# A change to a kernel

A Trainium2 kernel in Tile. Each change is traced through the code before it is run; then its result is given, and at the end why.

## The inputs

From the reference program:

~~~python
D_MODEL = 1024
BATCH = 1
SEQ = 256
DEPTH = 2
PLE_DIM = 256
NSA_HEADS = 8
NSA_HEAD_DIM = 64
NSA_GROUPS = 2
NSA_Q_PER_GROUP = NSA_HEADS // NSA_GROUPS
CMP_BLOCK = 32
CMP_STRIDE = 16
CMP_HIDDEN = 4 * NSA_HEAD_DIM
SLC_BLOCK = 64
N_SELECT = 16
WINDOW = 512
Q_BLOCK = 128
RET_HEADS = 4
RET_HEAD_DIM = 128
RET_CHUNK = 128
ROPE_BASE = 10000.0
D_FF = 4 * D_MODEL
EPS = 1e-6
MASK_VALUE = -1e30
FORCE_SCORE = 1e4
NSA_Q_W = NSA_HEADS * NSA_HEAD_DIM
NSA_KV_W = NSA_GROUPS * NSA_HEAD_DIM
NSA_GATE_W = 3 * NSA_HEADS
RET_W = RET_HEADS * RET_HEAD_DIM
IN_SPLITS = (NSA_Q_W, NSA_KV_W, NSA_KV_W, NSA_KV_W, NSA_KV_W, NSA_KV_W, NSA_KV_W, NSA_GATE_W,
             RET_W, RET_W, RET_W, RET_W, D_MODEL, D_MODEL)
D_IN = sum(IN_SPLITS)
HEAD_DIM = 64
MIX_WIDTH = D_MODEL
SB_WIDTH = MIX_WIDTH // 2
SB_HEADS = SB_WIDTH // HEAD_DIM
SSM_WIDTH = MIX_WIDTH - SB_WIDTH
SSM_GROUP = 16
SSM_GROUPS = SSM_WIDTH // SSM_GROUP
SSM_STATE = 64
DSA_HEADS = MIX_WIDTH // HEAD_DIM
def setup_inputs(seed=0):
    out = dict(first_inputs(seed))
    for name, value in second_inputs(seed + 1).items():
        if name != "x":
            out[name + "_2"] = value
    return out
def setup_inputs(seed=0):
    import zlib
    import numpy as np
    out = dict(_drawn_inputs(seed))
    spreads = {}
    factors = {'nsa_q_norm': 3.943,
     'nsa_k_norm': 3.636,
     'cmp_pos_k': 6.391,
     'cmp_pos_v': 2.844,
     'norm_ple': 3.099,
     'ssm_log_dt_2': 45.424,
     'ssm_lam_re_2': 64.0,
     'ssm_lam_im_2': 41.56,
     'ssm_b_re_2': 58.056,
     'ssm_b_im_2': 51.784,
     'ssm_c_re_2': 50.904,
     'ssm_c_im_2': 56.312,
     'ssm_b_glu_2': 53.031}
    for name, (base, spread) in spreads.items():
        noise = np.random.default_rng([zlib.crc32(name.encode()), seed]).standard_normal(out[name].shape)
        drawn = base * np.exp(spread * noise) if base else spread * noise
        out[name] = __import__('jax').numpy.asarray(drawn.astype(out[name].dtype))
    for name, factor in factors.items():
        out[name] = (out[name] * factor).astype(out[name].dtype)
    return out
~~~

## The kernel

This version passes the check below. Parts that the changes do not touch are left out, as marked.

~~~python
import math
from contextlib import ExitStack
import concourse.bass as bass
import concourse.tile as tile
from concourse import mybir
from concourse._compat import with_exitstack
F32 = mybir.dt.float32
F32R = mybir.dt.float32r
BF16 = mybir.dt.bfloat16
AF = mybir.ActivationFunctionType
ALU = mybir.AluOpType
AX = mybir.AxisListType.X
# ... lines 13 to 18 left out
def _units():
# ... lines 20 to 22 left out
    def put(key, *parts):
        u[key] = parts
# ... lines 25 to 28 left out
    for i in range(2):
        def nat(tag, name, cols, i=i):
            for h in range(2):
                put((tag, i, h), (name, i, ar(512) + 512 * h, cols))
# ... lines 33 to 35 left out
        for c in range(8):
            put(("w1", i, c), ("cmp_w1_k", i, ar(256) + 256 * c, ar(256)),
                ("cmp_w1_v", i, ar(256) + 256 * c, ar(256)))
        put(("w2", i), ("cmp_w2_k", i, ar(256), np.concatenate([ar(64), ar(64)])),
# ... lines 40 to 43 left out
        for c in range(4):
            put(("ma", i, c), ("w_in", i, ar(1024), ar(3352 + 256 * c, 3608 + 256 * c)))
        for c in range(4):
            put(("mb", i, c), ("w_in", i, ar(1024), ar(4376 + 256 * c, 4632 + 256 * c)))
        orows = np.concatenate([ar(64) + (g * 4 + j) * 64 for j in range(4) for g in range(2)])
        for c in range(4):
            put(("up", i, c), ("w_up_nsa", i, orows, ar(256) + 256 * c), ("w_up_ret", i, ar(512), ar(256) + 256 * c))
        for c in range(4):
            put(("out", i, c), ("w_out", i, ar(256) + 256 * c, ar(1024)))
        for c in range(16):
            put(("f1", i, c), ("w_ff1", i, ar(1024), ar(256) + 256 * c))
            put(("f2", i, c), ("w_ff2", i, ar(256) + 256 * c, ar(1024)))
        put(("ple", i), ("w_ple", i, ar(256), ar(1024)))
        for c in range(4):
            put(("pg", i, c), ("w_ple_gate", i, ar(1024), ar(256) + 256 * c))
    for c in range(2):
        put(("su", c), ("sb_ssm_w_in_2", 0, ar(1024), ar(1536 + 256 * c, 1792 + 256 * c)))
    for c in range(2):
        put(("sq", c), ("sb_ssm_w_in_2", 0, ar(1024), ar(256) + 256 * c))
    for c in range(2):
        put(("sk", c), ("sb_ssm_w_in_2", 0, ar(1024), ar(512 + 256 * c, 768 + 256 * c)))
    for c in range(2):
        put(("sv", c), ("sb_ssm_w_in_2", 0, ar(512) + 512 * c, ar(1024, 1536)))
    put(("glu",), ("ssm_w_glu_2", 0, ar(512), ar(512)))
    for r in range(2):
        for c in range(2):
            put(("so", r, c), ("sb_ssm_w_out_2", 0, ar(512) + 512 * r, ar(512) + 512 * c))
    for c in range(16):
        put(("f1", 2, c), ("mlp_w1_2", 0, ar(1024), ar(256) + 256 * c))
        put(("f2", 2, c), ("mlp_w2_2", 0, ar(256) + 256 * c, ar(1024)))
    put(("dqi",), ("dsa_w_in_2", 0, ar(1024), ar(1536, 1792)))
    put(("dki",), ("dsa_w_in_2", 0, ar(1024), np.tile(ar(1792, 1824), 4)))
    vw = np.concatenate([ar(1280, 1536), ar(1824, 1832)])
    for c in range(2):
        put(("dv", c), ("dsa_w_in_2", 0, ar(512) + 512 * c, vw))
    put(("dk",), ("dsa_w_in_2", 0, ar(1024), ar(1024, 1280)))
    pairs = [(2 * G + e) * 4 + r for G in range(2) for r in range(4) for e in range(2)]
    dq = np.concatenate([ar(64) + 64 * h for h in pairs])
    for c in range(4):
        put(("dq", c), ("dsa_w_in_2", 0, ar(1024), dq[256 * c:256 * c + 256]))
    for r in range(2):
        for c in range(2):
            put(("do", r, c), ("dsa_w_out_2", 0, dq[512 * r:512 * r + 512], ar(512) + 512 * c))
    for c in range(16):
        put(("f1", 3, c), ("mlp_w1_2", 1, ar(1024), ar(256) + 256 * c))
        put(("f2", 3, c), ("mlp_w2_2", 1, ar(256) + 256 * c, ar(1024)))
# ... lines 90 to 202 left out
def _sequence():
# ... lines 204 to 214 left out
    seq += [("su", 0), ("su", 1), ("sk", 0), ("sq", 0), ("sk", 1), ("sq", 1), ("sv", 0), ("sv", 1)]
# ... lines 216 to 225 left out
class _Env:
    BUFS = {"raw": 5, "hi": 5, "lo": 5, "ah": 8, "al": 8, "b8": 5, "b4": 7, "b2": 14, "b1": 7, "sm": 24, "s16": 32,
# ... lines 228 to 230 left out
    def __init__(self, ctx, tc, ws):
# ... lines 232 to 234 left out
        self.ps = {k: ctx.enter_context(tc.tile_pool(name="ps" + k, bufs=4, space=PSUM)) for k in "aw"}
        self.table, _ = _offsets()
# ... lines 237 to 242 left out
        self.after = ()
    def t(self, tag, shape, dt=F32):
        if tag not in self.pools:
            self.pools[tag] = self.ctx.enter_context(
                self.tc.tile_pool(name="p_" + tag, bufs=self.BUFS.get(tag, 1)))
        self.n += 1
        return self.pools[tag].tile(shape, dt, tag=tag, name=f"{tag}_{self.n}")
    def bank(self, kind="w"):
        self.n += 1
        return self.ps[kind].tile([128, 512], F32, tag="ps" + kind, name=f"ps{kind}_{self.n}")
# ... lines 253 to 257 left out
    def add(self, gen, after=()):
# ... lines 259 to 266 left out
        while any(g is item[0] for item in self.side for g in gens):
# ... lines 268 to 271 left out
    def run(self, gen):
        for _ in gen:
            self.step()
# ... lines 275 to 297 left out
    def _split(self, key):
        his, los = [], []
        for n, w in enumerate(self.raws.pop(key)):
            hi = self.t("hi", list(w.shape), F32R)
            lo = self.t("lo", list(w.shape), F32R)
            self.nc.scalar.activation(out=hi, in_=w, func=AF.Copy)
# ... lines 304 to 311 left out
    def warm(self, n, after=()):
        ps = self.bank().rearrange("p (a b) -> p a b", a=2)
        ones = self.ones.bitcast(BF16)
        with self.behind(after):
            for _ in range(n):
# ... lines 317 to 322 left out
    def natural(self, keys, act, ncol, emit, kind="a", between=lambda n: None):
        ah, al = act
        outs = [self.bank(kind) for _ in range(2)]
# ... lines 326 to 337 left out
        for T in range(2):
            emit(T, outs[T])
        yield
    def transposed(self, key, act, emit, kind="a", rows=None, piece=4):
        ah, al = act
        hi, lo = self.get(key) if rows is None else rows
        nkt, ncol = len(hi), hi[0].shape[-1]
        for b in range(0, ncol // 128, 2):
            bank = self.bank(kind).rearrange("p (n t) -> p n t", n=2)
            for k in range(nkt):
                for n in range(b, min(b + 2, ncol // 128)):
                    c = slice(128 * n, 128 * n + 128)
                    self.mm3(bank[:, n - b], hi[k][:, c], lo[k][:, c], ah[k], al[k], k == 0 and n == b, k == nkt - 1,
                             shared=True)
                if k % piece == piece - 1 and k < nkt - 1:
                    yield
            emit(b // 2, bank)
            yield
# ... lines 356 to 368 left out
def _hilo(e, hi, lo, src):
    return (e.nc.scalar.activation(out=hi, in_=src, func=AF.Copy),
            e.nc.vector.tensor_tensor(out=lo, in0=src, in1=hi.bitcast(F32), op=ALU.subtract))
class _Act:
    def __init__(self, e):
        self.e = e
        self.hi, self.lo = [], []
    def add(self, srcs, gains=None):
# ... lines 377 to 381 left out
        else:
            for k in range(2):
                g = gains[:, k:k + 1]
                a = e.nc.scalar.activation(out=h[:, k], in_=srcs[:, k], func=AF.Copy, scale=g)
# ... lines 386 to 393 left out
class _Norm(_Act):
# ... lines 395 to 398 left out
    def slice(self, xT, c):
        self.add(xT[:, 2 * c:2 * c + 2], self.g[:, 2 * c:2 * c + 2])
        if c == 0:
            self.e.after = self.last
        self.square(xT, c)
# ... lines 404 to 417 left out
    def stats(self, kind="w", prior=None, wait=1):
        e, K = self.e, self.K
        V, A, PE = e.nc.vector, e.nc.scalar, e.nc.tensor
        for _ in range(wait):
            yield
        ps = e.bank(kind)
# ... lines 424 to 441 left out
        ps = e.bank(kind)
# ... lines 443 to 445 left out
        A.activation(out=rb, in_=ps[:, :256], func=AF.Copy)
        self.rb = rb
@with_exitstack
def kernel_body(ctx: ExitStack, tc: tile.TileContext, x: bass.AP, p: bass.AP, prm1: bass.AP,
# ... lines 450 to 453 left out
    V, A, G, PE = nc.vector, nc.scalar, nc.gpsimd, nc.tensor
    def view(t, spec, base=0):
        table, _ = _cols(spec)
# ... lines 457 to 466 left out
    xT = e.t("b8", [128, 8, 256])
# ... lines 468 to 503 left out
    for i in range(2):
# ... lines 505 to 537 left out
        acc = [e.bank("a").rearrange("p (n t) -> p n t", n=2) for _ in range(4)]
        emb = []
        def load_emb(i=i):
            pt = e.t("b2", [128, 2, 256])
            nc.sync.dma_start(out=pt, in_=p[i])
            emb.extend(e.t("b2", [128, 2, 256], F32R) for _ in range(2))
# ... lines 544 to 554 left out
        def embed(*cs):
            for c in cs:
                rows = [[w[:, 256 * c:256 * c + 256] for w in ws] for ws in emb_rows]
                e.run(e.transposed(None, emb_act, lambda _, bank: pp.append(bank), kind="w", rows=rows))
# ... lines 559 to 579 left out
        for c in range(4):
            e.run(e.transposed(("pg", i, c), norm.pair, lambda _, bank: pend.append(bank)))
# ... lines 582 to 592 left out
def _pause(n):
    for _ in range(n):
# ... lines 595 to 609 left out
def _stack(e, dst, s, ps):
    for g in range(2):
        h = slice(64 * g, 64 * g + 64)
        r = slice(64 - 64 * g, 128 - 64 * g)
        e.nc.scalar.activation(out=dst[h, g, s], in_=ps[h], func=AF.Copy)
# ... lines 615 to 621 left out
        ps = e.bank().rearrange("p (h t) -> p h t", h=2)
# ... lines 623 to 629 left out
def _mixer1(e, K, P, i, norm, load_tables):
    nc = e.nc
    V, A, G, PE = nc.vector, nc.scalar, nc.gpsimd, nc.tensor
# ... lines 633 to 637 left out
        A.activation(out=dst, in_=bank[:, :n], func=AF.Identity, scale=norm.rc[:, T:T + 1])
    gates = e.t("gt", [128, 2, 24])
    zdup = e.t("b4", [128, 2, 4, 2, 64])
# ... lines 641 to 644 left out
        A.activation(out=gates[:, T], in_=bank[:, 256:280], func=AF.Identity, scale=norm.rc[:, T:T + 1])
    def side_kcvc():
        A.activation(out=gates, in_=gates, func=AF.Tanh, scale=0.5)
        V.tensor_scalar(out=gates, in0=gates, scalar1=0.5, scalar2=0.5, op0=ALU.mult, op1=ALU.add)
        kt2 = e.t("b8", [128, 4, 272])
        zbT = e.t("b4", [128, 16, 2, 2, 16])
        D["zbT"] = zbT
        yield
        for T in range(2):
# ... lines 654 to 657 left out
            if T == 0:
                A.activation(out=kt2[64:128, :, 0:127], in_=ps[64:128, :, 1:128], func=AF.Copy)
            else:
                A.activation(out=kt2[64:128, :, 127:255], in_=ps[64:128], func=AF.Copy)
# ... lines 662 to 674 left out
    kvn = e.t("b4", [128, 2, 512])
    kd = e.t("b4", [128, 2, 2, 256], F32R)
    kl = e.t("b2", [128, 2, 256], F32R)
    gqk = e.t("gqk", [128, 1])
    V.tensor_tensor(out=gqk, in0=P["gq"], in1=P["gk"], op=ALU.mult)
    def side_ksw():
# ... lines 681 to 686 left out
        V.tensor_scalar(out=rk, in0=rk, scalar1=1.0 / 64, scalar2=1e-6, op0=ALU.mult, op1=ALU.add)
# ... lines 688 to 696 left out
        ps = e.bank().rearrange("p (b t) -> p b t", b=2)
# ... lines 698 to 700 left out
        for g in range(2):
            h = slice(64 * g, 64 * g + 64)
            for r in (g, 1 - g):
                A.activation(out=kd[64 * r:64 * r + 64, g], in_=ps[h], func=AF.Copy, scale=gqk[h])
            V.scalar_tensor_tensor(out=kl[h], in0=ps[h], scalar=gqk[h], in1=kd[h, g].bitcast(F32),
                                   op0=ALU.mult, op1=ALU.subtract)
    zq = e.t("b4", [128, 2, 512])
    qd = e.t("b8", [128, 2, 4, 256], F32R)
# ... lines 709 to 715 left out
        V.tensor_scalar(out=rq8, in0=rq8, scalar1=1.0 / 64, scalar2=1e-6, op0=ALU.mult, op1=ALU.add)
        rpow(rq8)
        V.tensor_scalar(out=nrq8, in0=rq8, scalar1=-0.125, scalar2=None, op0=ALU.mult)
        V.tensor_scalar(out=rq8, in0=rq8, scalar1=0.125, scalar2=None, op0=ALU.mult)
        yield from _transpose4(e, K, lambda T: zq[:, T], qd, lambda d, s, ps: _stack(e, d, s, ps))
    D = {}
    e.run(e.natural([("kcvc", i, 0), ("kcvc", i, 1)], act, 280, lambda T, b: D.setdefault("kcvc", []).append(b)))
# ... lines 723 to 725 left out
    for T in range(2):
        put_kcvc(T, D["kcvc"][T])
# ... lines 728 to 733 left out
    e.run(e.natural([("ksw", i, 0), ("ksw", i, 1)], act, 512, lambda T, b: evac(kvn[:, T], b, 512, T)))
    s2 = side_ksw()
    e.add(s2)
    e.run(e.natural([("q", i, 0), ("q", i, 1)], act, 512, lambda T, b: evac(zq[:, T], b, 512, T)))
# ... lines 738 to 740 left out
    def compress(c):
# ... lines 742 to 744 left out
        for k in range(2):
            kt = 2 * c + k
            for cg in range(4):
                kv, hh = cg // 2, cg % 2
                o = kv * 256 + hh * 128
                PE.matmul(out=hid[0][32 * cg:32 * cg + 32, :128],
                          lhsT=D["zbT"][:, kt, kv].rearrange("p g n -> p (g n)"), rhs=w1[:, k, o:o + 128],
                          start=kt == 0, stop=kt == 15)
    full = e.t("b4", [128, 4, 256])
    pcT = e.t("b1", [128, 256])
    vc = e.t("b2", [128, 4, 2, 64])
    def side_cmp():
        h1 = e.t("b1", [128, 128])
        h2 = e.t("b1", [128, 128])
        V.tensor_copy(out=h1, in_=hid[0][:, :128])
        A.activation(out=h2, in_=h1, func=AF.Square)
        V.tensor_scalar(out=h2, in0=h2, scalar1=0.044715, scalar2=1.0, op0=ALU.mult, op1=ALU.add)
        V.tensor_tensor(out=h2, in0=h2, in1=h1, op=ALU.mult)
        A.activation(out=h2, in_=h2, func=AF.Tanh, scale=GELU_C)
        V.scalar_tensor_tensor(out=h1, in0=h2, scalar=1.0, in1=h1, op0=ALU.add, op1=ALU.mult)
        yield from _pause(2)
        ps = e.bank()
        PE.transpose(out=ps[:, :128], in_=h1, identity=ident)
        hT = e.t("b1", [128, 4, 32])
        hTr = e.t("b1", [128, 2, 4, 32])
        V.tensor_scalar(out=hT, in0=ps[:, :128].rearrange("p (c n) -> p c n", c=4), scalar1=0.5, scalar2=None,
                        op0=ALU.mult)
        V.tensor_copy(out=hTr, in_=hT[:, 2:4].unsqueeze(2).to_broadcast([128, 2, 4, 32]))
# ... lines 773 to 781 left out
        A.activation(out=sc[:32], in_=psk[0:32, :64], func=AF.Square, accum_out=rkc[:32])
        V.tensor_scalar(out=rkc[:32], in0=rkc[:32], scalar1=1.0 / 64, scalar2=1e-6, op0=ALU.mult, op1=ALU.add)
        rpow(rkc[:32])
        V.tensor_scalar(out=kc[:32], in0=psk[0:32, :128], scalar1=rkc[:32], scalar2=None, op0=ALU.mult)
        ps = e.bank()
# ... lines 787 to 790 left out
        A.activation(out=vcs, in_=ps[:, :64], func=AF.Copy)
# ... lines 792 to 795 left out
        ps = e.bank()
        PE.transpose(out=ps[:, :32], in_=kc[:32], identity=ident[:32, :32])
# ... lines 798 to 801 left out
        ps = e.bank()
# ... lines 803 to 807 left out
        A.activation(out=st, in_=ps[:, :256], func=AF.Copy)
        yield from _pause(3)
        sc = e.t("b1", [128, 2, 4, 2, 16])
        ps = e.bank()[:, :256].rearrange("p (t j h) -> p t j h", t=2, j=4)
# ... lines 812 to 825 left out
        V.tensor_reduce(out=mx, in_=pc, axis=AX, op=ALU.max)
        for T in range(2):
            V.tensor_tensor(out=pc[:, T], in0=pc[:, T], in1=bc(mx, T), op=ALU.subtract)
        A.activation(out=pc, in_=pc, func=AF.Exp)
# ... lines 830 to 833 left out
        V.tensor_reduce(out=mx, in_=pc, axis=AX, op=ALU.add)
        V.tensor_scalar(out=mx, in0=mx, scalar1=1e-30, scalar2=None, op0=ALU.max)
        V.reciprocal(out=mx, in_=mx)
        V.tensor_tensor(out=mx, in0=mx, in1=gates[:, :, 0::3], op=ALU.mult)
# ... lines 838 to 840 left out
        ps = e.bank()
        for T in range(2):
            PE.transpose(out=ps[:, 128 * T:128 * T + 128], in_=pc[:, T].rearrange("p h n -> p (h n)"), identity=ident)
        A.activation(out=pcT, in_=ps[:, :256], func=AF.Copy)
        yield from _pause(2)
        for j in range(0, 4, 2):
            while D.get("full", 0) < j + 2:
# ... lines 848 to 854 left out
    ohl = e.t("b8", [128, 2, 4, 256], F32R)
# ... lines 856 to 859 left out
    def stage_a(s):
        j, g, b = steps[s]
        hd = 2 * j + g
        ps = e.bank()
        if b == 0:
            _scores(e, ps[:, 0:256].rearrange("p (b n) -> p b n", b=2), qd[:, g, j, 0:128], g, kd[:, g, :, 0:128],
                    kl[:, :, 0:128], True)
            D["first"] = ps
        o1 = 256 - 256 * b
        _scores(e, ps[:, o1:o1 + 256], qd[:, g, j, 128:256], g, kd[:, g, b], kl[:, b], b == 1)
        pss = (D["first"][:, 128 * b:128 * b + 128], ps[:, o1:o1 + 256])
# ... lines 871 to 879 left out
        V.reciprocal(out=sm, in_=sm)
        V.tensor_tensor(out=sm, in0=sm, in1=gates[:, :, 3 * hd + 1 + b], op=ALU.mult)
# ... lines 882 to 885 left out
    def stage_b(s):
        sb = pr.pop(s)
        ps = e.bank()
# ... lines 889 to 893 left out
        else:
            A.activation(out=pt, in_=ps[:, :384], func=AF.Copy)
        pts[s] = pt
    def stage_c(s):
# ... lines 898 to 909 left out
        if b == 1:
            A.activation(out=full[:, j], in_=outs.pop(j)[:, :256], func=AF.Copy)
            D["full"] = j + 1
# ... lines 913 to 920 left out
    def put(nm):
        tiles = []
        R[nm] = tiles
        def emit(T, bank):
            z = e.t("b2", [128, 512]) if nm != "rv" else D["rv"][:, T]
            evac(z, bank, 512, T)
            tiles.append(z)
        return emit
    def side_rope(nm):
# ... lines 930 to 944 left out
        tr = e.t("b4", [128, 4, 256])
        yield from _transpose4(e, K, lambda T: rr[T], tr,
                               lambda d, s, ps: A.activation(out=d[:, s], in_=ps, func=AF.Copy))
        R[nm + "T"] = tr
    yhl = e.t("b8", [128, 2, 4, 256], F32R)
    yh, yl = yhl[:, 0], yhl[:, 1]
    def side_ret():
# ... lines 952 to 960 left out
        at = []
# ... lines 962 to 974 left out
        rv = D["rv"]
        for T in range(2):
            y = e.bank()
            for h in range(4):
                hs = slice(128 * h, 128 * h + 128)
                if T == 0:
                    PE.matmul(out=y[:, hs], lhsT=at[h][:, 0:128], rhs=rv[:, 0, hs])
                else:
                    PE.matmul(out=y[:, hs], lhsT=at[h][:, 128:256], rhs=rv[:, 0, hs], start=True, stop=False)
                    PE.matmul(out=y[:, hs], lhsT=at[h][:, 256:384], rhs=rv[:, 1, hs], start=False, stop=True)
# ... lines 985 to 989 left out
        V.tensor_scalar(out=ss, in0=ss, scalar1=1.0 / 128, scalar2=1e-6, op0=ALU.mult, op1=ALU.add)
        rpow(ss)
        V.tensor_scalar(out=ss, in0=ss, scalar1=0.5, scalar2=None, op0=ALU.mult)
        yn = []
        for T in range(2):
            y = e.t("b2", [128, 512])
            for h in range(4):
                hs = slice(128 * h, 128 * h + 128)
                V.scalar_tensor_tensor(out=y[:, hs], in0=yb[T][:, hs], scalar=ss[:, T, h:h + 1], in1=sg[T][:, hs],
# ... lines 999 to 1003 left out
    for m, nm in enumerate(("rk", "rq", "rv", "rg")):
        if nm == "rv":
            D["rv"] = e.t("b4", [128, 2, 512])
        e.run(e.natural([(nm, i, 0), (nm, i, 1)], act, 512, put(nm), between=lambda c: compress(2 * m + c)))
# ... lines 1008 to 1014 left out
    tg = [e.t("b8", [128, 4, 2, 256]), None]
    tb = {}
    def gate(dst, bank):
        V.tensor_tensor(out=dst, in0=bank, in1=norm.rb.unsqueeze(1).to_broadcast([128, 2, 256]), op=ALU.mult)
        A.activation(out=dst, in_=dst, func=AF.Tanh, scale=0.5)
    e.AHEAD = 1
    for c in range(4):
        e.run(e.transposed(("ma", i, c), act, lambda _, bank, c=c: gate(tg[0][:, c], bank), piece=2))
    acc = None
    mix = {}
    def put_mb(c):
        def emit(_, bank):
            tb[c] = e.t("b2", [128, 2, 256])
            gate(tb[c], bank)
        return emit
    def put_up(c):
        def emit(_, bank):
            mix.setdefault(c, []).append(bank)
            if len(mix[c]) < 2:
                return
            ya, yb = mix.pop(c)
            m, t = tg[0][:, c], tb.pop(c)
            V.scalar_tensor_tensor(out=m, in0=m, scalar=1.0, in1=ya, op0=ALU.add, op1=ALU.mult)
            V.scalar_tensor_tensor(out=t, in0=t, scalar=1.0, in1=yb, op0=ALU.add, op1=ALU.mult)
            V.tensor_tensor(out=m, in0=m, in1=t, op=ALU.add)
            mh = e.t("b2", [128, 2, 256], F32R)
            ml = e.t("b2", [128, 2, 256], F32R)
            _hilo(e, mh, ml, m)
            mix[c] = ([mh[:, 0], mh[:, 1]], [ml[:, 0], ml[:, 1]])
        return emit
    def out_rows(*cs):
        return e.rows_t([("out", i, c) for c in cs], acc, [mix.pop(c) for c in cs], cs[0] == 0, cs[-1] == 3)
    l4 = lambda t: [t[:, k] for k in range(4)]
    for c in range(4):
        for k in ((0, 1) if c == 0 else (c + 1,) if c < 3 else ()):
            e.run(e.transposed(("mb", i, k), act, put_mb(k), kind="w", piece=2 if c == 0 else 4))
        if c == 0:
            e.drain(sa, sc, *sr)
        hi, lo = e.get(("up", i, c))
        e.run(e.transposed(None, (l4(oh), l4(ol)), put_up(c), kind="w", rows=(hi[:4], lo[:4])))
        e.run(e.transposed(None, (l4(yh), l4(yl)), put_up(c), kind="w", rows=(hi[4:], lo[4:])))
        if c == 0:
            acc = [e.bank("a").rearrange("p (n t) -> p n t", n=2) for _ in range(4)]
        elif c < 3:
            e.run(out_rows(c - 1))
    e.run(out_rows(2, 3))
    return acc
def _mlp(e, i, act, rows, late=lambda: None):
    nc = e.nc
    rels = {}
    def f1(c):
        def emit(_, bank):
            r = e.t("b2", [128, 2, 256])
            nc.scalar.activation(out=r, in_=bank, func=AF.Relu)
            nc.vector.tensor_tensor(out=r, in0=r, in1=r, op=ALU.mult)
            h = e.t("b2", [128, 2, 256], F32R)
            l = e.t("b2", [128, 2, 256], F32R)
            _hilo(e, h, l, r)
            rels[c] = ([h[:, 0], h[:, 1]], [l[:, 0], l[:, 1]])
        e.run(e.transposed(("f1", i, c), act, emit, kind="w"))
    e.AHEAD = 1
    f1(0)
    for c in range(13):
        f1(c + 1)
        e.run(rows((c,), (rels.pop(c),)))
    late()
    f1(14)
    f1(15)
    e.run(rows((13, 14, 15), (rels[13], rels[14], rels[15])))
def _second(e, K, xT, act, S, ln, out, dump):
    nc, tc = e.nc, e.tc
    V, A, G, PE = nc.vector, nc.scalar, nc.gpsimd, nc.tensor
    P, C, ident, negones = S["P"], S["C"], K["ident"], K["negones"]
    lncol = P["ln"]
    new = lambda xn, which, i, final=False: _LayerNorm(e, K, lncol, ln, out, xn, which, i, final)
    D = {}
    act = act.pair
    uT = e.t("b4", [128, 4, 256])
    for c in range(2):
        e.run(e.transposed(("su", c), act,
                           lambda b, bank, c=c: A.activation(out=uT[:, 2 * c:2 * c + 2], in_=bank, func=AF.Copy)))
    e.drain_all()
    yT = e.t("b4", [128, 4, 256])
    run = _ssm_run(e, P, C, S, uT, yT)
    e.add(run)
    qT = e.t("b4", [128, 4, 256])
    kT = e.t("b4", [128, 4, 256])
    vn = e.t("b4", [128, 2, 512])
    chs, cls = [], []
    im = e.t("b1", [128, 2, 128], F32R)
    V.tensor_copy(out=im[:, 0], in_=ident)
    V.tensor_copy(out=im[:, 1], in_=C["smask"])
    smask2 = im[:, 1].unsqueeze(1).to_broadcast([128, 2, 128])
    sc, ws = {}, {}
    def stage_a(s):
        j, g = s // 2, s % 2
        hs = slice(64 * g, 64 * g + 64)
        ps = e.bank()
        diag = ps[:, :].rearrange("p (a q) -> p a q", a=4)[:, 0:4:2]
        PE.matmul(out=diag, lhsT=im[:, 0], rhs=smask2, start=True, stop=False, skip_group_check=True)
        PE.matmul(out=ps[:, 0:256], lhsT=kT[hs, j, 0:128], rhs=qT[hs, j, :], start=False, stop=False,
                  skip_group_check=True)
        PE.matmul(out=ps[:, 256:384], lhsT=kT[hs, j, 128:256], rhs=qT[hs, j, 128:256], start=False, stop=False,
                  skip_group_check=True)
        l = e.t("b2", [128, 384])
        A.activation(out=l, in_=ps[:, :384], func=AF.Abs)
        A.activation(out=l, in_=l, func=AF.Exp, scale=-1.0)
        A.activation(out=l, in_=l, func=AF.Ln, bias=1.0)
        V.scalar_tensor_tensor(out=l, in0=ps[:, :384], scalar=0.0, in1=l, op0=ALU.max, op1=ALU.add)
        sc[s] = (ps, l)
    def stage_b(s):
        ps, sp = sc.pop(s)
        PE.matmul(out=ps[:, 0:256], lhsT=C["negtri"], rhs=sp[:, 0:256], start=False, stop=False,
                  skip_group_check=True)
        PE.matmul(out=ps[:, 128:256], lhsT=negones, rhs=sp[:, 256:384], start=False, stop=False,
                  skip_group_check=True)
        PE.matmul(out=ps[:, 256:384], lhsT=C["negtri"], rhs=sp[:, 256:384], start=False, stop=True,
                  skip_group_check=True)
        w = e.t("b2", [128, 384])
        A.activation(out=w, in_=ps[:, :384], func=AF.Exp)
        ws[s] = w
    def stage_c(j):
        o = e.bank()
        for kt in range(2):
            for gg in range(2):
                q0, h = 128 * kt, 2 * j + gg
                PE.matmul(out=o[64 * gg:64 * gg + 64, q0:256], lhsT=vn[:, kt, 64 * h:64 * h + 64],
                          rhs=ws[2 * j + gg][:, 256 * kt:256 * kt + 256 - q0], start=kt == 0, stop=kt == 1)
        if j % 2 == 0:
            chs.append(e.t("ah", [128, 2, 256], F32R))
            cls.append(e.t("al", [128, 2, 256], F32R))
        _hilo(e, chs[-1][:, j % 2], cls[-1][:, j % 2], o[:, :256])
        D["done"] = j + 1
    def side_attention():
        ready, lag = [], 1
        for s in range(8 + lag):
            while s >= 4 and "qk" not in D:
                yield
            if s < 8:
                stage_a(s)
            if s >= lag:
                stage_b(s - lag)
                if (s - lag) % 2:
                    ready.append((s - lag) // 2)
            yield
            if ready and "v" in D:
                stage_c(ready.pop(0))
        while ready:
            yield
            stage_c(ready.pop(0))
    def put(dst, k, s=1.0):
        def emit(_, bank):
            D["put"] = A.activation(out=dst[:, 2 * k:2 * k + 2], in_=bank, func=AF.Copy, scale=s)
        return emit
    e.run(e.transposed(("sk", 0), act, put(kT, 0)))
    with e.behind((D["put"],)):
        A.preload_act_table_set("natural_log_exp_and_others")
    e.run(e.transposed(("sq", 0), act, put(qT, 0, 0.125)))
    sa = side_attention()
    e.add(sa)
    e.run(e.transposed(("sk", 1), act, put(kT, 1)))
    e.run(e.transposed(("sq", 1), act, put(qT, 1, 0.125)))
    D["qk"] = True
    e.run(e.natural([("sv", 0), ("sv", 1)], act, 512,
                    lambda T, bank: A.activation(out=vn[:, T], in_=bank, func=AF.Copy)))
    D["v"] = True
    l4 = lambda t: [t[:, k] for k in range(4)]
    l2 = lambda ts: [t[:, k] for t in ts for k in range(2)]
    norm = new(None, 0, 0)
    acc = [[None, None], [None, None]]
    ai = e.t("ai", [128, 128])
    V.tensor_scalar(out=ai, in0=ident, scalar1=ALPHA, scalar2=None, op0=ALU.mult)
    def residual(c):
        for T in range(2):
            acc[T][c] = e.bank("a")
            for k in range(4):
                PE.matmul(out=acc[T][c][:, 128 * k:128 * k + 128], lhsT=xT[:, 4 * c + k, 128 * T:128 * T + 128], rhs=ai,
                          start=k == 0, stop=False, skip_group_check=True)
    residual(0)
    e.step()
    block = e.get(("so", 0, 0))
    while D.get("done", 0) < 2:
        e.step()
    rows = lambda c, T, block, ks: _rows(e, acc[T][c], (l2(chs), l2(cls)), T, block, ks)
    for T in range(2):
        rows(0, T, block, (0, 1))
        e.step()
    e.drain(sa)
    for T in range(2):
        rows(0, T, block, (2, 3))
    e.drain(run)
    yg = _gelu2(e, yT, [128, 4, 256], "b4")
    ghl = e.t("b8", [128, 2, 4, 256], F32R)
    gh, gl = ghl[:, 0], ghl[:, 1]
    _hilo(e, gh, gl, yg)
    bg = e.t("sm", [128, 4])
    V.tensor_scalar(out=bg, in0=P["bg"], scalar1=0.5, scalar2=None, op0=ALU.mult)
    def glu(b, bank):
        ch = e.t("ah", [128, 2, 256], F32R)
        cl = e.t("al", [128, 2, 256], F32R)
        for n in range(2):
            k = 2 * b + n
            t = e.t("b1", [128, 256])
            A.activation(out=t, in_=bank[:, n], func=AF.Tanh, scale=0.25, bias=bg[:, k:k + 1])
            V.scalar_tensor_tensor(out=t, in0=t, scalar=1.0, in1=yg[:, k], op0=ALU.add, op1=ALU.mult)
            A.activation(out=ch[:, n], in_=t, func=AF.Copy, scale=0.25)
            V.scalar_tensor_tensor(out=cl[:, n], in0=t, scalar=0.25, in1=ch[:, n].bitcast(F32),
                                   op0=ALU.mult, op1=ALU.subtract)
        chs.append(ch)
        cls.append(cl)
    residual(1)
    e.run(e.transposed(("glu",), (l4(gh), l4(gl)), glu, kind="w"))
    block = e.get(("so", 0, 1))
    for T in range(2):
        rows(1, T, block, range(4))
    def last_rows(blocks, acts, acc, norm, k0=4):
        for T in range(2):
            for c in range(2):
                for ks in (range(4, 6), range(6, 8)):
                    with e.behind((e.mlast,) if T else ()):
                        _rows(e, acc[T][c], acts, T, blocks[c], [k for k in ks if T or k >= k0], stop=True)
                    if (T, c, ks) == (1, 1, range(4, 6)):
                        norm.middle()
                norm.half(acc, T, c)
        return norm.finish()
    def mlp(i, act, norm):
        acc = [[e.bank("a") for _ in range(2)] for _ in range(2)]
        def f2(cs, rels):
            first, last = cs[0] == 0, cs[-1] == 15
            parts = []
            for c, rel in zip(cs, rels):
                hi, lo = e.get(("f2", i, c), 16 - c if last and i < 3 else 15 - c if last else None)
                parts += [(rel[0][k], rel[1][k], hi[k], lo[k]) for k in range(2)]
            if last:
                head, tail = parts[:1], parts[1:]
            else:
                head, tail = parts, []
            order = [(T, h, p) for p in head for T in range(2) for h in range(2)]
            order += [(T, h, p) for T in range(2) for h in range(2) for p in tail]
            for m, (T, h, p) in enumerate(order):
                s = slice(128 * T, 128 * T + 128)
                hs = slice(512 * h, 512 * h + 512)
                with e.behind((e.mlast,) if T and last and m >= 4 * len(head) else ()):
                    e.mm3(acc[T][h], p[0][:, s], p[1][:, s], p[2][:, hs], p[3][:, hs],
# ... lines 1259 to 1284 left out
class _LayerNorm:
    def __init__(self, e, K, lncol, ln, out, xn, which, i, final):
        self.e, self.K, self.xn, self.final, self.out = e, K, xn, final, out
        self.gb = []
        for v in range(2):
            t = e.t("b4", [128, 1024])
# ... lines 1291 to 1294 left out
        self.xo = e.t("b8", [128, 2, 1024])
        self.v, self.st, self.src = [], [], []
        self.hi, self.lo = [], []
    def half(self, acc, T, h):
        e, V, G = self.e, self.e.nc.vector, self.e.nc.gpsimd
        hs = slice(512 * h, 512 * h + 512)
        if h == 0:
            self.v.append(e.t("b4", [128, 1024]))
# ... lines 1303 to 1307 left out
        else:
            V.scalar_tensor_tensor(out=v[:, hs], in0=self.xn[:, T, hs], scalar=ALPHA, in1=acc[T][h], op0=ALU.mult,
                                   op1=ALU.add)
            src.append(v[:, hs])
        V.bn_stats(out=self.st[T][:, h], in_=src[h])
# ... lines 1313 to 1315 left out
        V.bn_aggr(out=mv, in_=self.st[T])
        r = e.t("sm", [128, 1])
        V.tensor_scalar(out=r, in0=mv[:, 1:2], scalar1=1e-5, scalar2=None, op0=ALU.add)
        self.glast = self.pow = G.tensor_tensor(out=r, in0=r, in1=self.K["mhalf"][:, :1], op=ALU.pow)
        mu = mv[:, 0:1]
        gain = lambda hs: V.scalar_tensor_tensor(out=v[:, hs], in0=src[hs.start // 512], scalar=mu,
                                                 in1=self.gb[0][:, hs], op0=ALU.subtract, op1=ALU.mult)
        bias = lambda hs: V.scalar_tensor_tensor(out=self.xo[:, T, hs], in0=v[:, hs], scalar=r,
                                                 in1=self.gb[1][:, hs], op0=ALU.mult, op1=ALU.add)
        halves = slice(0, 512), slice(512, 1024)
        if self.final:
            for hs in halves:
                gain(hs)
            for hs in halves:
                bias(hs)
                e.nc.sync.dma_start(out=self.out[0, 128 * T:128 * T + 128, hs], in_=self.xo[:, T, hs])
# ... lines 1332 to 1335 left out
        V.scalar_tensor_tensor(out=n, in0=mu, scalar=-1.0, in1=r, op0=ALU.mult, op1=ALU.mult)
# ... lines 1337 to 1344 left out
    def turn(self, T):
        e, A = self.e, self.e.nc.scalar
        if T == 0:
            self.hi = [e.t("ah", [128, 2, 256], F32R) for _ in range(4)]
            self.lo = [e.t("al", [128, 2, 256], F32R) for _ in range(4)]
# ... lines 1350 to 1372 left out
        e, V, G = self.e, self.e.nc.vector, self.e.nc.gpsimd
# ... lines 1374 to 1395 left out
        e.after = (self.alast, self.vlast)
# ... lines 1397 to 1412 left out
def _ssm_prepare(e, K, S, prm2, cc, view):
    nc = e.nc
    V, A, G, PE = nc.vector, nc.scalar, nc.gpsimd, nc.tensor
# ... lines 1416 to 1419 left out
    bc_t = e.t("b4", [128, 1024])
# ... lines 1421 to 1433 left out
        V.tensor_tensor(out=o, in0=a, in1=b, op=op)
# ... lines 1435 to 1444 left out
    A.activation(out=dt, in_=P["ldt"], func=AF.Exp)
    mag = s16()
    V.tensor_tensor(out=mag, in0=lr, in1=dt, op=ALU.mult)
    A.activation(out=mag, in_=mag, func=AF.Exp)
# ... lines 1449 to 1454 left out
        V.scalar_tensor_tensor(out=o, in0=k, scalar=-c, in1=r, op0=ALU.mult, op1=ALU.add)
# ... lines 1456 to 1462 left out
    V.tensor_copy(out=fh, in_=f)
    fl = tt(f, fh.bitcast(F32), ALU.subtract)
    cosE = e.t("b8", [128, 16, 128])
    sinE = e.t("b8", [128, 16, 128])
# ... lines 1467 to 1474 left out
        V.tensor_scalar(out=kk, in0=ph, scalar1=MAGIC, scalar2=MAGIC, op0=ALU.add, op1=ALU.subtract)
# ... lines 1476 to 1479 left out
        V.tensor_scalar(out=kk, in0=ph, scalar1=MAGIC, scalar2=MAGIC, op0=ALU.add, op1=ALU.subtract)
        G.tensor_tensor(out=ph, in0=ph, in1=kk, op=ALU.subtract)
        A.activation(out=kk, in_=ph, func=AF.Abs)
# ... lines 1483 to 1486 left out
    A.activation(out=cs, in_=r, func=AF.Abs)
    A.activation(out=sn, in_=r, func=AF.Sin)
    A.activation(out=cs, in_=cs, func=AF.Sin, scale=-1.0, bias=halfpi)
    for q in range(2):
        s = slice(8 * q, 8 * q + 8)
        A.activation(out=sinE[:, s], in_=sinE[:, s], func=AF.Sin, scale=w2pi)
        A.activation(out=cosE[:, s], in_=cosE[:, s], func=AF.Sin, scale=-w2pi, bias=halfpi)
# ... lines 1494 to 1498 left out
    V.reciprocal(out=den, in_=den)
# ... lines 1500 to 1502 left out
    V.tensor_tensor(out=m2, in0=mag, in1=mag, op=ALU.mult)
# ... lines 1504 to 1519 left out
    cexp = e.t("b8", [128, 4, 16, 32])
# ... lines 1521 to 1529 left out
    bexp = [e.t("b4", [128, 16, 2, 32]) for _ in range(2)]
    bT = e.t("b8", [128, 2, 8, 128])
# ... lines 1532 to 1542 left out
    ps = e.bank()[:, :128].rearrange("p (k c) -> p k c", k=4)
# ... lines 1544 to 1553 left out
    for c in range(2):
# ... lines 1555 to 1558 left out
        for half in range(2):
# ... lines 1560 to 1564 left out
            A.activation(out=bT[:, c, 4 * half:4 * half + 4], in_=ps.rearrange("p (k n) -> p k n", k=4), func=AF.Copy)
            yield
    S.update(cos=cosE, sin=sinE, m=m2, bT=bT, cexp=cexp, k0=k0)
def _ssm_run(e, P, C, S, uT, yT):
# ... lines 1569 to 1581 left out
                    PE.matmul(out=y[h, 0, 1:128], lhsT=S["cexp"][:, v, 4 * k + q], rhs=w[:, q, c, 0:127],
                              start=False, stop=v == 3, skip_group_check=True)
        V.scalar_tensor_tensor(out=yT[:, k].rearrange("p (j r) -> p r j", r=2), in0=u, scalar=P["d"][:, k:k + 1],
                               in1=y, op0=ALU.mult, op1=ALU.add)
    up = e.t("b4", [128, 4, 2, 128])
    for q in range(4):
        for r in range(2):
            o = 64 * (q % 2) + 32 * r
            src = uT[32 * q:32 * q + 32].rearrange("p k (j r) -> p r k j", r=2)[:, r]
            if r:
                G.tensor_copy(out=up[o:o + 32, :, q // 2], in_=src)
            else:
                A.activation(out=up[o:o + 32, :, q // 2], in_=src, func=AF.Copy)
    yield
    prev = None
    for k in range(4):
        w = e.t("b4", [128, 4, 2, 128])
        xs = e.t("b4", [128, 4, 2, 128])
        s = slice(4 * k, 4 * k + 4)
        mt = e.t("b2", [128, 4, 128])
        G.tensor_tensor(out=mt, in0=C["j01"].unsqueeze(1).to_broadcast([128, 4, 128]),
                        in1=S["m"][:, s].unsqueeze(2).to_broadcast([128, 4, 128]), op=ALU.mult)
        for q in range(4):
            h = slice(64 * (q % 2), 64 * (q % 2) + 64)
            ps = e.bank()[:, :256].rearrange("p (c j) -> p c j", c=2)
            for c in range(2):
                PE.matmul(out=ps[:, c], lhsT=S["bT"][h, c, 2 * k + q // 2], rhs=up[h, k, q // 2])
            st = 4 * k + q
            tc_ = e.t("b1", [128, 2, 128])
            ts_ = e.t("b1", [128, 2, 128])
            V.tensor_tensor(out=tc_, in0=ps, in1=S["cos"][:, st].unsqueeze(1).to_broadcast([128, 2, 128]), op=ALU.mult)
            V.tensor_tensor(out=ts_, in0=ps, in1=S["sin"][:, st].unsqueeze(1).to_broadcast([128, 2, 128]), op=ALU.mult)
            G.tensor_tensor(out=w[:, q, 0], in0=tc_[:, 0], in1=ts_[:, 1], op=ALU.add)
            G.tensor_tensor(out=w[:, q, 1], in0=tc_[:, 1], in1=ts_[:, 0], op=ALU.subtract)
            for c in range(2):
                V.tensor_tensor_scan(out=xs[:, q, c], data0=mt[:, q], data1=w[:, q, c], initial=0.0,
                                     op0=ALU.mult, op1=ALU.add)
            if q % 2:
                yield
        if prev is not None:
            outputs(*prev)
        cosb = S["cos"][:, s]
        sinb = S["sin"][:, s]
        ta = e.t("b2", [128, 4, 128])
        tb = e.t("b2", [128, 4, 128])
        V.tensor_tensor(out=ta, in0=xs[:, :, 0], in1=cosb, op=ALU.mult)
        G.tensor_tensor(out=tb, in0=xs[:, :, 1], in1=sinb, op=ALU.mult)
        V.tensor_tensor(out=w[:, :, 0], in0=ta, in1=tb, op=ALU.subtract)
        tc2 = e.t("b2", [128, 4, 128])
        td = e.t("b2", [128, 4, 128])
        V.tensor_tensor(out=tc2, in0=xs[:, :, 1], in1=cosb, op=ALU.mult)
        G.tensor_tensor(out=td, in0=xs[:, :, 0], in1=sinb, op=ALU.mult)
        V.tensor_tensor(out=w[:, :, 1], in0=tc2, in1=td, op=ALU.add)
        prev = (k, w)
        yield
    outputs(*prev)
def _dsa(e, act, C, ident, mask1, l2, acc, ai, xn):
    nc = e.nc
    V, A, G, PE = nc.vector, nc.scalar, nc.gpsimd, nc.tensor
    qi = e.t("b2", [128, 2, 256])
    ki = e.t("b1", [128, 256])
    e.run(e.transposed(("dki",), act, lambda b, bank: A.activation(out=ki, in_=bank[:, 0], func=AF.Copy)))
    e.run(e.transposed(("dqi",), act, lambda b, bank: A.activation(out=qi, in_=bank, func=AF.Copy)))
    vw = e.t("b4", [128, 2, 264])
    e.run(e.natural([("dv", 0), ("dv", 1)], act, 264,
                    lambda T, bank: A.activation(out=vw[:, T], in_=bank[:, :264], func=AF.Copy)))
    span = ((0, 128), (128, 256))
    idx = e.t("b2", [128, 384])
    work = e.t("b2", [128, 384])
    dm = e.t("b2", [128, 384])
    def side_index():
        for h in range(8):
            hs = slice(32 * (h % 4), 32 * (h % 4) + 32)
            ps = e.bank()
            for T, (o, n) in enumerate(span):
                PE.matmul(out=ps[:, o:o + n], lhsT=qi[hs, h // 4, 128 * T:128 * T + 128], rhs=ki[hs, :n])
            r = e.t("b2", [128, 384])
            A.activation(out=r, in_=ps[:, :384], func=AF.Relu)
            for T, (o, n) in enumerate(span):
                sl = slice(o, o + n)
                prev = mask1[:, 256 - n:] if h == 0 else idx[:, sl]
                V.scalar_tensor_tensor(out=idx[:, sl], in0=r[:, sl], scalar=vw[:, T, 256 + h:257 + h], in1=prev,
                                       op0=ALU.mult, op1=ALU.add)
        for it in range(8):
            src = work if it else idx
            m8 = [e.t("sm", [128, 8]) for _ in range(2)]
            for T, (o, n) in enumerate(span):
                V.max(out=m8[T], in_=src[:, o:o + n])
            for T, (o, n) in enumerate(span):
                V.match_replace(out=work[:, o:o + n], in_to_replace=m8[T], in_values=src[:, o:o + n],
                                imm_value=-3e38)
        V.tensor_tensor(out=dm, in0=work, in1=idx, op=ALU.is_equal)
        V.scalar_tensor_tensor(out=dm, in0=dm, scalar=FAR, in1=C["negd"], op0=ALU.mult, op1=ALU.add)
        yield from _attention(e, 16, stage_a, stage_b, stage_c, 2, lambda s: len(queries) > min(s, 15) // 4)
    queries = []
    kd = e.t("b4", [128, 2, 2, 256], F32R)
    kl = e.t("b2", [128, 2, 256], F32R)
    qd = [e.t("b8", [128, 8, 256], F32R) for _ in range(2)]
    def put_k(_, bank):
        for g in range(2):
            h = slice(64 * g, 64 * g + 64)
            for r in (g, 1 - g):
                A.activation(out=kd[64 * r:64 * r + 64, g], in_=bank[h], func=AF.Copy)
            V.tensor_tensor(out=kl[h], in0=bank[h], in1=kd[h, g].bitcast(F32), op=ALU.subtract)
    def put_q(c):
        def emit(_, bank):
            for n in range(2):
                k = 2 * c + n
                for g in range(2):
                    h, r = slice(64 * g, 64 * g + 64), slice(64 - 64 * g, 128 - 64 * g)
                    sc = C["qsc"][h, k:k + 1]
                    A.activation(out=qd[g][h, k], in_=bank[h, n], func=AF.Copy, scale=sc)
                    V.scalar_tensor_tensor(out=qd[g][r, k], in0=bank[h, n], scalar=sc,
                                           in1=qd[g][h, k].bitcast(F32), op0=ALU.mult, op1=ALU.subtract)
            queries.append(c)
        return emit
    pr, pts = {}, {}
    chs, cls = [], []
    done = [0]
    def stage_a(s):
        t, g = s // 2, s % 2
        sb = e.t("b2", [128, 384])
        mn = e.t("sm", [128, 2])
        sm = e.t("sm", [128, 2])
        ps = e.bank()
        for T, (o, n) in enumerate(span):
            _scores(e, ps[:, o:o + n], qd[g][:, t, 128 * T:128 * T + 128], g, kd[:, g, t // 4, :n], kl[:, t // 4, :n],
                    T == 0)
        for T, (o, n) in enumerate(span):
            sl = slice(o, o + n)
            V.tensor_tensor_reduce(out=sb[:, sl], in0=ps[:, sl], in1=dm[:, sl],
                                   scale=C["nsl"][:, s:s + 1], scalar=3e38, op0=ALU.add,
                                   op1=ALU.min, accum_out=mn[:, T:T + 1])
            A.activation(out=sb[:, sl], in_=sb[:, sl], func=AF.Exp, scale=-1.0, bias=mn[:, T:T + 1],
                         accum_out=sm[:, T:T + 1])
        V.reciprocal(out=sm, in_=sm)
        for T, (o, n) in enumerate(span):
            sl = slice(o, o + n)
            V.tensor_scalar(out=sb[:, sl], in0=sb[:, sl], scalar1=sm[:, T:T + 1], scalar2=None, op0=ALU.mult)
        pr[s] = sb
    def stage_b(s):
        sb = pr.pop(s)
        ps = e.bank()
        for n in range(3):
            PE.transpose(out=ps[:, 128 * n:128 * n + 128], in_=sb[:, 128 * n:128 * n + 128], identity=ident)
        pt = e.t("b2", [128, 384])
        A.activation(out=pt, in_=ps[:, :384], func=AF.Copy)
        pts[s] = pt
    def stage_c(s):
        t, g = s // 2, s % 2
        if g == 0:
            return
        o = e.bank()
        for kt in range(2):
            for gg in range(2):
                q0 = 128 * kt
                v0 = ((t // 4) * 2 + gg) * 64
                PE.matmul(out=o[64 * gg:64 * gg + 64, q0:256], lhsT=vw[:, kt, v0:v0 + 64],
                          rhs=pts[s - 1 + gg][:, 256 * kt:256 * kt + 256 - q0], start=kt == 0, stop=kt == 1)
        if t % 2 == 0:
            chs.append(e.t("ah", [128, 2, 256], F32R))
            cls.append(e.t("al", [128, 2, 256], F32R))
        _hilo(e, chs[-1][:, t % 2], cls[-1][:, t % 2], o[:, :256])
        done[0] = t + 1
    sa = side_index()
    e.add(sa)
    e.run(e.transposed(("dk",), act, put_k))
    for c in range(4):
        e.run(e.transposed(("dq", c), act, put_q(c), piece=4))
    def wait(k):
        while done[0] <= k:
            e.step()
    for c in range(2):
        block = e.get(("do", 0, c))
# ... lines 1756 to 1790 left out
~~~

## The check

Each version is built for the chip and then run in the instruction-level simulator with its race detector on. The run must end, and the outputs must be finite and agree with the reference within bounds. A version can fail by a data race, a semaphore race, a deadlock, NaN or inf, wrong values, a read of memory that it has not written, or a refusal by the build. The simulator fills memory that was never written with NaN and refuses most reads of bytes that still belong to an earlier tile. Tile gives a tile its slot at its first write; tiles of one tag take their slots in the order in which the code first writes them, while other ready work may be reordered; a deadlock over slots is found when the kernel is built.

## Change 1, to the kernel above

~~~diff
--- before.py
+++ after.py
@@ -1098,7 +1098,9 @@
     run = _ssm_run(e, P, C, S, uT, yT)
     e.add(run)
     qT = e.t("b4", [128, 4, 256])
-    kT = e.t("b4", [128, 4, 256])
+    kT = e.t("b8", [128, 2, 4, 256])
+    for g in range(2):
+        V.memset(kT[64 - 64 * g:128 - 64 * g, g], 0.0)
     vn = e.t("b4", [128, 2, 512])
     chs, cls = [], []
     im = e.t("b1", [128, 2, 128], F32R)
@@ -1108,13 +1110,12 @@
     sc, ws = {}, {}
     def stage_a(s):
         j, g = s // 2, s % 2
-        hs = slice(64 * g, 64 * g + 64)
         ps = e.bank()
         diag = ps[:, :].rearrange("p (a q) -> p a q", a=4)[:, 0:4:2]
         PE.matmul(out=diag, lhsT=im[:, 0], rhs=smask2, start=True, stop=False, skip_group_check=True)
-        PE.matmul(out=ps[:, 0:256], lhsT=kT[hs, j, 0:128], rhs=qT[hs, j, :], start=False, stop=False,
+        PE.matmul(out=ps[:, 0:256], lhsT=kT[:, g, j, 0:128], rhs=qT[:, j, :], start=False, stop=False,
                   skip_group_check=True)
-        PE.matmul(out=ps[:, 256:384], lhsT=kT[hs, j, 128:256], rhs=qT[hs, j, 128:256], start=False, stop=False,
+        PE.matmul(out=ps[:, 256:384], lhsT=kT[:, g, j, 128:256], rhs=qT[:, j, 128:256], start=False, stop=False,
                   skip_group_check=True)
         l = e.t("b2", [128, 384])
         A.activation(out=l, in_=ps[:, :384], func=AF.Abs)
@@ -1166,13 +1167,19 @@
         def emit(_, bank):
             D["put"] = A.activation(out=dst[:, 2 * k:2 * k + 2], in_=bank, func=AF.Copy, scale=s)
         return emit
-    e.run(e.transposed(("sk", 0), act, put(kT, 0)))
+    def put_k(k):
+        def emit(_, bank):
+            for g in range(2):
+                h = slice(64 * g, 64 * g + 64)
+                D["put"] = A.activation(out=kT[h, g, 2 * k:2 * k + 2], in_=bank[h], func=AF.Copy)
+        return emit
+    e.run(e.transposed(("sk", 0), act, put_k(0)))
     with e.behind((D["put"],)):
         A.preload_act_table_set("natural_log_exp_and_others")
     e.run(e.transposed(("sq", 0), act, put(qT, 0, 0.125)))
     sa = side_attention()
     e.add(sa)
-    e.run(e.transposed(("sk", 1), act, put(kT, 1)))
+    e.run(e.transposed(("sk", 1), act, put_k(1)))
     e.run(e.transposed(("sq", 1), act, put(qT, 1, 0.125)))
     D["qk"] = True
     e.run(e.natural([("sv", 0), ("sv", 1)], act, 512,
~~~

### Trace

**1. The hunks.**
- Hunk 1: `kT` moves from tag `b4`, `[128, 4, 256]`, to tag `b8`, `[128, 2, 4, 256]`. Two `V.memset` calls zero partitions 64-127 of plane g=0 and partitions 0-63 of plane g=1.
- Hunk 2: `stage_a` drops `hs`. Both score matmuls contract over all 128 partitions, with `lhsT=kT[:, g, j, ...]` and `rhs=qT[:, j, ...]`, into the same `psw` bank columns.
- Hunk 3: `put_k` replaces `put(kT, k)`. It makes two ScalarE copies per emit, from `bank[h]` into `kT[h, g, 2k:2k+2]`. `D["put"]` becomes the second copy.

**2. Bytes and coverage of kT.** One tile is 2*4*256*4 = 8192 bytes per partition, the same as `cosE` (16*128*4 = 8192), so the slot size does not grow. For g=0, the memset covers rows 64-127 and `put_k` covers rows 0-63. For g=1, the memset covers rows 0-63 and `put_k` covers rows 64-127. `put_k(0)` fills j 0-1 and `put_k(1)` fills j 2-3. Every element gets a writer. Stages with s >= 4 (j >= 2) wait on `"qk" not in D`, set after both `put_k(1)` and `put(qT, 1, 0.125)`. No unwritten byte is read.

**3. Arithmetic.** For g=0, rows 64-127 of the stationary operand are 0.0 and rows 64-127 of `qT` are finite values of the other head, so they contribute 0. The sum equals the old 64-row product. For j=0, g=1 the same holds with the halves exchanged. The output still covers 128 partitions and columns 0-255 and 256-383 of one bank.

**4. PSUM bits and operand rules.** The `diag` matmul with `start=True` clears the bits over its bank and all four quadrants. It writes columns 0-127 and 256-383. The next matmul adds on 0-127 and overwrites on 128-255, where the bits are clear; the third adds on 256-383. This is unchanged and matches the Trainium skill's PSUM page. The memsets start at partitions 64 and 0. The ScalarE copies read PSUM and write SBUF on the same partitions. These operands are legal.

**5. Slots of tag b8.** `BUFS` gives `"b8": 5`. Does a sixth tile fit when `kT` is first written? The tiles live there:
- `cosE = e.t("b8", [128, 16, 128])`, read in `_ssm_run` as `S["cos"]`, last at k=3 through `cosb`.
- `sinE`, tag `b8`, read likewise through `sinb`.
- `cexp = e.t("b8", [128, 4, 16, 32])`, read in `outputs`, last by the closing `outputs(*prev)`.
- `bT = e.t("b8", [128, 2, 8, 128])`, read by `lhsT=S["bT"][h, c, 2 * k + q // 2]`, last with index 7 at k=3, q=3.
- `xT`, printed as `e.t("b8", [128, 8, 256])`, read by `residual(0)` and by `residual(1)`. The second comes after `e.drain(run)` and reads slices 4-7. A reassignment in an omitted line is possible, but the reader still needs eight slices of 256 floats.

With that `xT`, all five slots are full. The new memsets are the first write of a sixth tile. The earliest release is the bT one, after the last SSM matmul at k=3; cos and sin follow. In the old code `kT` took a `b4` slot, and the next `b8` tile, `ghl`, came after `e.drain(run)`, when cos, sin, bT and cexp had no further reader.

**6. Can the SSM finish while kT waits?** Late allocation alone only stalls the memsets, because Tile may run other ready work. The question is whether the SSM needs something held by work that waits for `kT`. `_ssm_run` takes one `psw` bank per q with `ps = e.bank()[:, :256]`, and `e.bank()` defaults to kind "w", whose pool has `bufs=4`. Attention's `stage_a` also takes `ps = e.bank()` from that pool.

The generator has one yield after `up`, then two inside each k and one at its end: 1 + 3*4 = 13. Taking one advance per main yield (the body of `step` is left out):
- `("sk", 0)` has 8 row tiles with piece 4: one yield after k=3 and one after `emit`, so two steps. `("sq", 0)` gives two more. The SSM has passed `up` and is leaving k=0.
- `e.add(sa)` follows. `("sk", 1)` and `("sq", 1)` give four more steps. Attention traces `stage_a(0)` to `stage_a(3)`, and the SSM reaches about k=2, since eight yields are 1 + 3 + 3 + 1.
- The bT read of k=3, q=3 is near the twelfth yield, so it is written after all four of these stages.

**7. What stage_a holds.** `stage_a(0)` first writes its bank through `diag`, which needs only `im` and `smask2`, so it gets a slot. Its next matmul reads `kT[:, 0, 0, 0:128]`, which waits for the memset and for `put_k(0)`, hence for a `b8` slot. The bank is kept in `sc[s] = (ps, l)` until the `Exp` of `stage_b`, so it cannot be released. `stage_a(1)`, `(2)` and `(3)` do the same. These are four banks of a four-slot tag, all pending on `kT`.

**8. Closing the cycle.** The SSM banks of k=3 come later in the order of tag `psw` and need one of those four slots. Same-tag tiles are first written in code order, so they cannot pass ahead of the blocked stages. The chain is: SSM k=3 bank -> `stage_a` bank release -> score matmul -> `kT` -> a `b8` slot -> last reads of bT, cos and sin -> SSM k=3 bank. A somewhat different stepping ratio does not help unless the SSM finishes before attention starts, and the four main yields before `e.add(sa)` speak against that.

**9. The main path.** `sk0`'s "a" bank is released only after its copies into `kT`. The "a" pool also has four buffers: sk0, sq0, sk1 and sq1 fill it, so the two `sv` banks wait on `kT` too. This offers no escape. `xT` cannot free its slot either before `residual(1)` has read it.

**10. The remaining place.** `with e.behind((D["put"],))` now names the second of two ScalarE copies. Both Copies precede the table preload on that strict-FIFO engine, so this closes. Dropping `kT` from `b4` only relieves that tag.

**11. Weighing.** Values, coverage and operand rules all close. The slot count does not: five live `b8` tiles, a sixth needed by attention, and the four `psw` banks held by attention while the SSM still needs them to release a `b8` slot. The forecast is a slot deadlock found at the build. The remaining doubt is the tag of the `xT` passed to `_second` and the unseen body of `step`.

Verdict before the run: it deadlocks (chance of passing: 9 in 100).

### Result

The version deadlocked.

~~~text
DeadlockException: Deadlock detected!
Tile b8_1680_10381 (needed by I-10382, InstMemset from kernel.py::1103) is waiting for a slot of tag 'b8' of pool 'p_b8' (bufs=5); all of that tag's slots are held by b8_1325_7819, b8_1326_7820, b8_1399_8323, b8_1419_8445, b8_4_90.
Tile psw_1779_10886 (needed by I-10887, InstMatmult from kernel.py::1615) is waiting for a slot of tag 'psw' of pool 'psw' (bufs=4); all of that tag's slots are held by psw_1733_10644, psw_1741_10701, psw_1756_10781, psw_1768_10846.
Tile psa_1827_11101 (needed by I-11102, InstMatmult from kernel.py::1198) is waiting for a slot of tag 'psa' of pool 'psa' (bufs=4); all of that tag's slots are held by psa_1689_10400, psa_1723_10593, psa_1771_10860, psa_1772_10861.
Tile hi_1858_11258 (needed by I-11260, InstActivation from kernel.py::303) is waiting for a slot of tag 'hi' of pool 'p_hi' (bufs=5); all of that tag's slots are held by hi_1796_10977, hi_1798_10981, hi_1838_11154, hi_1840_11158, hi_1856_11254.
Tile raw_1860_11262 (needed by I-11263, InstDMACopy from kernel.py::284) is waiting for a slot of tag 'raw' of pool 'p_raw' (bufs=5); all of that tag's slots are held by raw_1778_10872, raw_1800_10985, raw_1801_10987, raw_1842_11162, raw_1843_11164.
If the tiles on a line above must be live at the same time, raise bufs= for their tag or give some of them another tag.
  line 1794, in kernel: with _tile.TileContext(nc, schedule_with_timeline_sim=True) as tc:
~~~

## Trying a fix

Steps 5 to 9 found it: the memset of line 1103 needs a sixth `b8` slot, five being held (`bufs=5`). Four held `psw` banks stop the SSM matmul of line 1615, which must come first. Repair: store the padded keys outside `b8`, adding no `b4` tile.

~~~diff
--- before.py
+++ after.py
@@ -1099,7 +1099,8 @@
     e.add(run)
     qT = e.t("b4", [128, 4, 256])
-    kT = e.t("b8", [128, 2, 4, 256])
+    kT = [[e.t(tag, [128, 2, 256]) for tag in ("ah", "al")] for _ in range(2)]
     for g in range(2):
-        V.memset(kT[64 - 64 * g:128 - 64 * g, g], 0.0)
+        for half in range(2):
+            V.memset(kT[g][half][64 - 64 * g:128 - 64 * g], 0.0)
     vn = e.t("b4", [128, 2, 512])
     chs, cls = [], []
@@ -1114,7 +1115,8 @@
         diag = ps[:, :].rearrange("p (a q) -> p a q", a=4)[:, 0:4:2]
         PE.matmul(out=diag, lhsT=im[:, 0], rhs=smask2, start=True, stop=False, skip_group_check=True)
-        PE.matmul(out=ps[:, 0:256], lhsT=kT[:, g, j, 0:128], rhs=qT[:, j, :], start=False, stop=False,
+        kj = kT[g][j // 2][:, j % 2]
+        PE.matmul(out=ps[:, 0:256], lhsT=kj[:, 0:128], rhs=qT[:, j, :], start=False, stop=False,
                   skip_group_check=True)
-        PE.matmul(out=ps[:, 256:384], lhsT=kT[:, g, j, 128:256], rhs=qT[:, j, 128:256], start=False, stop=False,
+        PE.matmul(out=ps[:, 256:384], lhsT=kj[:, 128:256], rhs=qT[:, j, 128:256], start=False, stop=False,
                   skip_group_check=True)
         l = e.t("b2", [128, 384])
@@ -1172,5 +1174,5 @@
             for g in range(2):
                 h = slice(64 * g, 64 * g + 64)
-                D["put"] = A.activation(out=kT[h, g, 2 * k:2 * k + 2], in_=bank[h], func=AF.Copy)
+                D["put"] = A.activation(out=kT[g][k][h], in_=bank[h], func=AF.Copy)
         return emit
     e.run(e.transposed(("sk", 0), act, put_k(0)))
~~~

Tags `ah` and `al` have eight slots each. Per tag, the incoming activations likely hold four, the padded keys two and the attention part of `chs` or `cls` two: exactly eight. The `glu` tiles come after `e.drain(run)` and can reuse slots of finished activations or keys. The new tiles are 2048 bytes, as the printed ones are, so space should not grow. An unseen holder of either tag is the main risk; values and coverage stay as in the change. Chance of passing: 86 in 100.

The patched version passed the check.

The pass confirms that four tiles of `ah` and `al` fit beside the other users; it was not run on a chip. The patch cures the fault for the check, adds no ordering line, and keeps the zero-padded 128-row contraction. It gives up spare `ah` and `al` slots. "Steps 5 to 9 found it" is too wide: step 9's claim that sk0, sq0, sk1 and sq1 fill the "a" pool and so hold back the `sv` banks is false. The slot counts rested on left-out lines.

## Why change 1 failed

The deciding rule is the one stated under "The check": a tile takes its slot at its first write, and tiles of one tag are first written in code order. So an SSM bank cannot pass the attention banks written before it.

The same bank order stood in the passing kernel. There `kT` took a `b4` slot and did not wait for the last reads of the SSM tables, so the attention banks could finish and be freed.

On a chip. The build stops while the instructions are being ordered, so no program exists and nothing reaches a chip.

The trace in hindsight. Steps 5, 7 and 8 decided it, and the message's `b8` and `psw` lines bear them out.

- Step 9 is false: "sk0, sq0, sk1 and sq1 fill it, so the two `sv` banks wait". The `qT` copies need no `kT`, so the sq banks free. The consecutive holders `psa_1771` and `psa_1772` are likely the `sv` pair, and I-11102, a `residual(0)` matmul, is what waits.
- Step 8 names "SSM k=3 bank" as the waiter. By step 6's own count of eight resumes (1 + 3 + 3 + 1), the next bank belongs to k=2, q=2, so k=2 is likelier; the chain holds either way. Its sentence that another stepping ratio helps only if "the SSM finishes before attention starts" is too strict: it would be enough for the bT read of k=3, q=3 to be written before `stage_a(0)`, since that read frees a `b8` slot.
- Step 10 says "Both Copies precede the table preload". `D["put"]` names only the second copy, and FIFO does not fix the scheduler's order, but both copies read one PSUM bank of one tile, a pair that Tile keeps in traced order, so the first precedes the preload too. The patched version keeps these two copies and passed, which does not show their order.

Step 6 rested on the left-out `step`. The doubt over `xT`'s tag is largely answered by `b8_4_90`, a very early `b8` tile that is still held.

To carry over. When a tile moves to another tag, count that tag's live tiles at its first write and find the work that frees the earliest one. Then check whether work that waits for the moved tile already holds all slots of some tag, here the PSUM banks, that the freeing work needs.
